# A change to a kernel

A Trainium2 kernel in raw Bass. Each change is traced through the code before it is run; then its result is given, and at the end why.

## The inputs

From the reference program:

~~~python
D_MODEL = 1024
BATCH = 1
SEQ = 512
DEPTH = 1
MLSTM_HEADS = 4
MLSTM_HEAD_DIM = D_MODEL // MLSTM_HEADS
MLSTM_WIDTH = MLSTM_HEADS * MLSTM_HEAD_DIM
MLSTM_CONV = 4
MLSTM_CHUNK = 128
ATTN_GROUPS = ((128, 1), (512, 4), (2048, 16))
ATTN_HEADS_PER_GROUP = 8
ATTN_HEAD_DIM = 64
ATTN_N_GROUPS = len(ATTN_GROUPS)
ATTN_HEADS = ATTN_N_GROUPS * ATTN_HEADS_PER_GROUP
ATTN_WIDTH = ATTN_HEADS * ATTN_HEAD_DIM
ATTN_OUT = ATTN_HEADS_PER_GROUP * ATTN_HEAD_DIM
ATTN_BLOCK = 128
N_BUCKETS = 32
MAX_DISTANCE = 2048
D_FF = -(-8 * D_MODEL // (3 * 256)) * 256
EPS = 1e-6
IN_SIZES = (MLSTM_WIDTH, MLSTM_WIDTH, MLSTM_WIDTH, 2 * MLSTM_HEADS, MLSTM_WIDTH,
            ATTN_WIDTH, ATTN_WIDTH, ATTN_WIDTH, 2 * D_MODEL)
IN_WIDTH = sum(IN_SIZES)
GLA_HEADS = 4
GLA_DK = 128
GLA_DV = 256
GLA_GATE_RANK = 16
GLA_TAU = 16.0
GLA_CHUNK = 64
NSA_HEADS = 8
NSA_GROUPS = 2
NSA_REP = NSA_HEADS // NSA_GROUPS
NSA_DH = 64
NSA_CMP_LEN = 32
NSA_CMP_STRIDE = 16
NSA_SLC_LEN = 64
def setup_inputs(seed=0):
    out = dict(first_inputs(seed))
    for name, value in second_inputs(seed + 1).items():
        if name != "x":
            out[name + "_2"] = value
    return out
def setup_inputs(seed=0):
    import zlib
    import numpy as np
    out = dict(_drawn_inputs(seed))
    spreads = {}
    factors = {'conv_b': 5.586, 'mlstm_norm_g': 4.632, 'nsa_cmp_pe_k_2': 29.98, 'norm_ffn_g': 3.435}
    for name, (base, spread) in spreads.items():
        noise = np.random.default_rng([zlib.crc32(name.encode()), seed]).standard_normal(out[name].shape)
        drawn = base * np.exp(spread * noise) if base else spread * noise
        out[name] = jnp.asarray(drawn.astype(out[name].dtype))
    for name, factor in factors.items():
        out[name] = (out[name] * factor).astype(out[name].dtype)
    return out
~~~

## The kernel

This version passes the check below. Parts that the changes do not touch are left out, as marked.

~~~python
import numpy as np
import concourse.bass as bass
from concourse import mybir
from contextlib import ExitStack
D = 1024
S = 512
DFF = 2816
NR = 3
NW = 3
FFN_PARTS = [(0, 8), (8, 16), (16, 22)]
EPS = 1e-6
NEG = -1e30
# ... lines 13 to 27 left out
def unit_order():
    u = []
    def add(name, j, k0=0, k=8):
        u.append((name, j, k0, k))
    def ffn(sfx):
        for a, b in FFN_PARTS:
            for t in range(a, b):
                add("gate" + sfx, t)
                add("up" + sfx, t)
# ... lines 37 to 61 left out
    for j in range(8):
        add("pb", j, 0, 4)
    for j in range(8):
# ... lines 65 to 79 stand in the diff
    for j in range(8):
        add("mg", j)
        add("pg", j)
# ... lines 83 to 92 left out
class Queue:
# ... lines 94 to 106 left out
    def op(self, fn, *tokens):
        self.wait(*tokens)
        self.n += 1
        self.items.append((fn, self.sem, 1))
        return (self.sem, self.n)
# ... lines 112 to 119 left out
    def last(self):
        return (self.sem, self.n) if self.n else None
# ... lines 122 to 132 left out
def build(nc, xT_d, wst_d, con_d, col_d, relb_d, oh_d, wa2_d, w2_d, out_d, scr_d):
# ... lines 134 to 138 left out
    AX = mybir.AxisListType.X
    ctx = ExitStack()
    with ctx:
# ... lines 142 to 147 left out
        HH = sb("HH", [128, 8, 512], r32)
        HL = sb("HL", [128, 8, 512], r32)
        AH = sb("AH", [128, 8, 512], r32)
        AL = sb("AL", [128, 8, 512], r32)
# ... lines 152 to 156 left out
        AR = sb("AR", [128, ARN])
        PS = ctx.enter_context(nc.psum_tensor("PS", [128, 8, 512], f32))
        PE = Queue(sem("s_pe"))
        AC = Queue(sem("s_act"))
        DV = Queue(sem("s_dve"))
        GP = Queue(sem("s_pool"))
# ... lines 163 to 172 left out
        V, A, T, G = nc.vector, nc.scalar, nc.tensor, nc.gpsimd
        RB = sb("RB", [128, 512])[:, :]
        VT = sb("VT", [128, 512])
        GT = sb("GT", [128, 96])
        RC = sb("RC", [128, 16])
        HX, AX_ = (HH, HL), (AH, AL)
# ... lines 179 to 195 left out
        def act(out, in_, func, *tok, **kw):
            return AC.op(lambda: A.activation(out, in_, func, **kw), *tok)
        def acopy(out, in_, *tok, scale=1.0):
            return AC.op(lambda: A.activation(out, in_, ACT.Copy, scale=scale), *tok)
        def tt(out, a, b, op, *tok):
            return DV.op(lambda: V.tensor_tensor(out, a, b, op), *tok)
        def ts(out, a, s1, s2, op0, op1, *tok):
            return DV.op(lambda: V.tensor_scalar(out, a, s1, s2, op0, op1), *tok)
        def stt(out, a, s, b, op0, op1, *tok):
            return DV.op(lambda: V.scalar_tensor_tensor(out=out, in0=a, scalar=s, in1=b, op0=op0, op1=op1), *tok)
        def ptt(out, a, b, op, *tok):
            return GP.op(lambda: G.tensor_tensor(out, a, b, op), *tok)
        def vcopy(out, in_, *tok):
            return DV.op(lambda: V.tensor_copy(out, in_), *tok)
# ... lines 210 to 215 left out
        free = [None] * 8
# ... lines 217 to 223 left out
        PR = Ring([0, 1])
        TR = Ring([5, 6])
        SB = [2, 3, 4]
        OB = 7
# ... lines 228 to 250 left out
        def split_next():
# ... lines 252 to 259 left out
            gone = used.get(i - NW)
            th = acopy(hi, raw, loaded[i], gone)
            low = ptt if i % 2 and order[i][0] in BUSY_DVE else tt
            tl = low(lo, raw, f(hi), ALU.subtract, loaded[i], th, gone)
            split_done.append([th, tl])
            load_more()
        def open_unit(key):
# ... lines 267 to 269 left out
            while len(split_done) < min(i + NW, len(order)) and len(split_done) - NW < len(used):
                split_next()
            return i
        class Filler:
# ... lines 274 to 276 left out
            def step(self):
                while self.gens:
# ... lines 279 to 281 left out
                    except StopIteration:
                        self.gens.pop(0)
            def __call__(self, w=1):
                self.acc += w * self.total / self.points
                while self.done < int(self.acc + 1e-6):
                    self.step()
                    self.done += 1
# ... lines 289 to 301 stand in the diff
                for g in list(gens):
                    try:
                        next(g)
                    except StopIteration:
                        gens.remove(g)
        def run(gen):
            try:
                while True:
                    next(gen)
            except StopIteration as e:
                return e.value
        def proj(*a):
            return run(gproj(*a))
        def gproj(name, j, X, xtok, k0=0, nk=8):
            i = open_unit((name, j, k0, nk))
            b, fr = PR.take()
            XH, XL = X
# ... lines 319 to 324 stand in the diff
                t = mm(PS[:, b, :], wl, XH[:, k, :], False, k == nk - 1, inc=(k == nk - 1))
                if k % 2 and k < nk - 1:
                    if k == nk // 2 - 1:
                        flush()
                    yield
# ... lines 330 to 335 stand in the diff
        def split_from(bank_or_sb, XH, XL, j, *tok):
            th = acopy(XH[:, j, :], bank_or_sb, *tok)
            tl = tt(XL[:, j, :], bank_or_sb, f(XH[:, j, :]), ALU.subtract, th, *tok)
            return [th, tl]
        s_col = AC.dma(lambda: nc.scalar.dma_start(COL[:, :], col_d), d_col)
# ... lines 341 to 347 left out
        def mark(name):
            PE.items.append((name, 'mark', 0))
        def fence():
            F = [PE.last(), AC.last(), DV.last(), GP.last()]
            GP.wait(*F)
            AC.wait(*F)
            DV.wait(*F)
            return F
        class Stats:
            def __init__(self, sq, acc):
                self.sq, self.acc, self.n, self.last, self.t, self.rest = sq, acc, 0, [None, None], None, None
            def add(self, src, *tok, scale=1.0):
                q = self.n % 2
                dst = self.acc if self.n == 0 else self.sq[q]
                t1 = act(dst, src, ACT.Square, *tok, self.last[q], scale=scale)
                if self.n == 7:
                    self.rest = (dst, t1)
                else:
                    self.t = t1 if self.n == 0 else ptt(self.acc, self.acc, dst, ALU.add, t1, self.t)
                    self.last[q] = None if self.n == 0 else self.t
                self.n += 1
                return t1
            def fold(self):
                b, fr = TR.take()
                for q in range(4):
                    mm(PS[:, b, q:q + 1], self.acc[:, q * 128:(q + 1) * 128], con("mean", 0, 1), True, False,
                       self.t, fr, s_c)
                    t = mm(PS[:, b, q:q + 1], self.rest[0][:, q * 128:(q + 1) * 128], con("mean", 0, 1), False, True,
                           self.rest[1], inc=(q == 3))
                return b, t
        RBT = [None]
        def broadcast(dst, c, *tok, gone=None):
            b, fr = TR.take()
            for q in range(4):
                x = c[:, q:q + 1]
                x = bass.AP(x.tensor, x.offset, [list(x.ap[0]), [0, 128]])
                t = mm(PS[:, b, q * 128:(q + 1) * 128], x, ident(), True, True, *tok, fr, s_c, inc=(q == 3))
            free[b] = acopy(dst, PS[:, b, :], t, gone)
            return free[b]
# ... lines 387 to 392 stand in the diff
            te = broadcast(RB if dst is None else dst, RC[:, 0:4], t, gone=list(tok))
            if dst is None:
                RBT[0] = te
            return te
        def power(dst, src, scale, *tok, n=1):
            t = GP.op(lambda: G.tensor_scalar(dst, src, scale, EPS, ALU.mult, ALU.add), *tok)
            return ptt(dst, dst, col("nhalf", 0, n=n), ALU.pow, t)
        def scaled(dst, b, t, *tok, p0=0, p1=128, scale=None):
            if scale is None:
                return tt(dst, PS[p0:p1, b, :], RB[p0:p1, :], ALU.mult, t, RBT[0], *tok)
            return stt(dst, PS[p0:p1, b, :], scale, RB[p0:p1, :], ALU.mult, ALU.mult, t, RBT[0], *tok)
        def operand(j, src, g, X, *tok):
            th = act(X[0][:, j, :], src, ACT.Copy, *tok, scale=g)
            tl = stt(X[1][:, j, :], src, g, f(X[0][:, j, :]), ALU.mult, ALU.subtract, th, *tok)
            return [th, tl]
        st0 = Stats([AR[:, 0:512], AR[:, 512:1024]], AR[:, 1024:1536])
        GG = COL[:, COLS["pre2"]:COLS["pre2"] + 8]
        AC.wait(s_col)
        DV.wait(s_col)
        GP.wait(s_col)
        tgg = tt(GG, COL[:, COLS["final_g"]:COLS["final_g"] + 8], COL[:, COLS["pre2"]:COLS["pre2"] + 8], ALU.mult)
        htok = []
        for j in range(8):
            htok.append(operand(j, XT[:, j, :], col("mix_g", j), HX, xtok[j]))
            st0.add(XT[:, j, :], xtok[j])
            if j in (1, 3):
# ... lines 419 to 425 stand in the diff
        hk = [ar(1024), ar(1024)]
        hv = [ar(1028), ar(1028)]
        so = ar(1024)
# ... lines 429 to 434 left out
        WT = ar(1280)
# ... lines 436 to 439 left out
        g4 = [ar(512) for _ in range(4)]
# ... lines 441 to 443 left out
        def conv(name, h, j):
            b, t = yield from gproj(name, 2 * h + j, HX, htok)
            c = (0 if name == "qm" else 8) + 2 * h + j
            dst = (hq if name == "qm" else hk)[h % 2][:, j * 512:(j + 1) * 512]
            t1 = scaled(xc[:, 4:516], b, t, conv_free[0])
            free[b] = t1
            t2 = DV.op(lambda: V.memset(xc[:, 0:4], 0.0), conv_free[0])
            t3 = ts(yc, xc[:, 1:513], col("conv_w", 4 * c), col("conv_b", c), ALU.mult, ALU.add, t1, t2, conv_free[1])
            for q in range(1, 4):
                t3 = stt(yc, xc[:, 1 + q:513 + q], col("conv_w", 4 * c + q), yc, ALU.mult, ALU.add, t3)
            conv_free[0] = t3
            t4 = act(th_, yc, ACT.Tanh, t3, conv_free[1], scale=0.5)
            def end():
                mq[(h, name, j)] = conv_free[1] = stt(dst, th_, 1.0, yc, ALU.add, ALU.mult, t4, last_att.get(h - 2))
            pending.append(end)
# ... lines 459 to 467 left out
        def vproj(h, j):
# ... lines 469 to 471 left out
            def end():
                x, y = to_tokens(yf, hv[h % 2].rearrange("p (t e) -> p t e", t=4)[:, :, j * 128:(j + 1) * 128], t1,
                                 last_att.get(h - 2))
                vt_free[0] = x
                mq[(h, "vm", j)] = y
            pending.append(end)
            yield
        def sig_tile(done, dst, b, t, *tok):
            t0 = scaled(dst, b, t, *tok)
            free[b] = t0
            t1 = act(dst, dst, ACT.Tanh, t0, scale=0.5)
            pending.append(lambda: done(ts(dst, dst, 0.5, 0.5, ALU.mult, ALU.add, t1)))
        so_free = [None, None]
        def oproj(h, j):
            b, t = yield from gproj("om", 2 * h + j, HX, htok)
# ... lines 487 to 495 left out
        def pair_units(hp, tmp, tmpfree):
            sl = SLOT[hp % 2]
            def one(g, kind):
                b, t = yield from gproj(("qa", "ka", "va")[kind], 4 * g + hp, HX, htok)
                o = (3 * g + kind) * 512
                gone = pair_last.get(hp - 2)
                if kind < 2:
                    tk = scaled(sl[:, o:o + 512], b, t, gone, scale=0.125 if kind == 0 else None)
                    free[b] = tk
                else:
                    t1 = scaled(tmp, b, t, tmpfree[0])
                    free[b] = t1
                    def end():
                        x, tk = to_tokens(tmp, sl[:, o:o + 512].rearrange("p (t e) -> p t e", t=4), t1, gone)
                        tmpfree[0] = x
                        pair_tok[hp].append(tk)
                    pending.append(end)
                if kind < 2:
                    pair_tok.setdefault(hp, []).append(tk)
# ... lines 515 to 522 stand in the diff
            t1 = scaled(r[0], b, t, p0=0, p1=4)
            t2 = scaled(r[1], b, t, p0=32, p1=36)
            free[b] = t2
            t1 = ts(r[0], r[0], col("bif", 0, 0, 4), None, ALU.add, ALU.bypass, t1)
            t2 = ts(r[1], r[1], col("bif", 1, 0, 4), None, ALU.add, ALU.bypass, t2)
            t3 = stt(r[2], r[1], -1.0, r[1], ALU.mult, ALU.max, t2)
            t4 = act(r[2], r[2], ACT.Exp, t3, scale=-1.0)
            t5 = act(r[2], r[2], ACT.Ln, t4, bias=col("one", 0, 0, 4))
            t7 = DV.op(lambda: V.memset(r[3], 1.0))
            yield
            yield
            yield
            t6 = stt(r[1], r[1], 0.0, r[2], ALU.min, ALU.subtract, t5, t2)
            t8 = DV.op(lambda: V.tensor_tensor_scan(r[2], r[3], r[1], 0.0, ALU.mult, ALU.add), t6, t7)
            gtk["a"] = tt(r[0], r[0], r[2], ALU.subtract, t8)
            gtk["M"] = DV.op(lambda: V.tensor_tensor_scan(r[1], r[3], r[0], 0.0, ALU.mult, ALU.max), gtk["a"])
            t11 = tt(r[2], r[2], r[1], ALU.add, gtk["M"])
# ... lines 540 to 549 stand in the diff
            tp(PS[:, b, 4 * s:4 * s + 4], r[0][:, s * 128:(s + 1) * 128], ident(4), t9, fr)
            tc = tp(PS[:, b, 16 + 4 * s:20 + 4 * s], r[2][:, s * 128:(s + 1) * 128], ident(4), t12, inc=(s == 3))
        tcol = vcopy(acol, PS[:, b, 0:16], tc)
        tcol = vcopy(ecol, PS[:, b, 16:32], tc)
        free[b] = tcol
        ar = Arena(0)
        SP.wait(GP.last(), AC.last(), DV.last())
        DV.wait(GP.last())
# ... lines 558 to 560 left out
        t1 = DV.op(lambda: V.memset(tab[32:33, :], NEG))
        tv = []
        for g in range(3):
            for a, n in ((0, 512), (512, 128)):
                b, fr = TR.take()
                tm = mm(PS[0:24, b, 0:n], tab[0:33, :], oh[0:33, g * 640 + a:g * 640 + a + n], True, True,
                        t0, t1, fr, inc=True)
                free[b] = acopy(vecs[0:24, g * 640 + a:g * 640 + a + n], PS[0:24, b, 0:n], tm)
                tv = free[b]
        tvec = SP.dma(lambda: nc.sync.dma_start(scr_d.rearrange("g h i -> h g i"),
                                                vecs[0:24, :].rearrange("p (g i) -> p g i", g=3)), d_vec, tv)
        AC.wait(tvec)
# ... lines 573 to 578 stand in the diff
        hm_free = [None]
        yf_free = [None]
        ya = VT[:, :]
        for h in range(4):
            units = [oproj(h, j) for j in (0, 1)]
            units += head_units(h + 1) if h < 3 else pair_units(0, ptmp, conv_free)
            filler = Filler(units, 16)
# ... lines 586 to 593 left out
            for s in range(4):
# ... lines 595 to 600 left out
                E = Et[s % 2]
                t1 = tt(Md, Mb[:, s * 128:(s + 1) * 128], con("big"), ALU.add, tmb, e_free[0])
                t2 = act(E[:, 0:128], Md, ACT.Exp, t1, tcol, e_free[s % 2], scale=-1.0,
# ... lines 604 to 606 left out
                if n > 128:
                    t2 = act(E[:, 128:n], Mb[:, (s + 1) * 128:512], ACT.Exp, tmb, scale=-1.0,
                             bias=acol[:, 4 * s + h:4 * s + h + 1])
                t3 = stt(WT[:, wo[s]:wo[s] + n], PS[:, b, 0:n], 1.0 / 64.0, E[:, 0:n], ALU.mult, ALU.mult, t, t2,
                         wt_free[0])
                e_free = [t3, t3]
                free[b] = t3
                tw.append(t3)
                filler()
                DV.wait(md_free)
# ... lines 617 to 625 left out
            for t_ in range(4):
# ... lines 627 to 636 left out
                t2 = DV.op(lambda d=d: V.reciprocal(d, d), t1)
                hmv = hm[:, t_ * 256:(t_ + 1) * 256]
                t3 = AC.op(lambda hmv=hmv, b=b, d=d: A.activation(hmv, PS[:, b, 0:256], ACT.Copy, scale=d),
                           t2, hm_free[0])
                free[b] = t3
                st6 = stat[:, 8 + 6 * t_:14 + 6 * t_]
                t4 = DV.op(lambda hmv=hmv, st6=st6: V.bn_stats(st6, hmv), t3)
                mv = stat[:, 32 + 2 * t_:34 + 2 * t_]
                t5 = DV.op(lambda mv=mv, st6=st6: V.bn_aggr(mv, st6), t4)
                hmt.append(t5)
                if t_ == 2:
                    t3p = power(rs[:, 0:3], var[:, 0:3], 1.0, hmt[2], n=3)
                if t_ == 3:
# ... lines 650 to 656 left out
            for j in (0, 1):
                b, fr = TR.take()
                for t_ in range(4):
                    t = tp(PS[:, b, t_ * 128:(t_ + 1) * 128], hm[:, t_ * 256 + j * 128:t_ * 256 + j * 128 + 128],
                           ident(), t2, fr, inc=(t_ == 3))
                t3 = stt(ya, PS[:, b, :], col("mnorm", 2 * h + j), so[:, j * 512:(j + 1) * 512], ALU.mult, ALU.mult,
                         t, mq[(h, "om", j)], yf_free[0])
                free[b] = t3
                so_free[j] = t3
                t4 = split_from(ya, AH, AL, 2 * h + j, t3)
                yf_free[0] = t4
                ya_tok[2 * h + j] = t4
                hm_free[0] = t
                filler()
            filler.drain()
# ... lines 672 to 677 stand in the diff
        BI = [ar(1280), ar(1280)]
        SS = [ar(1280), ar(1280)]
        PT = ar(1280)
# ... lines 681 to 700 left out
        for j in range(8):
            b, t = proj("ga", j, HX, htok)
            st_ = []
            sig_tile(st_.append, sgt, b, t, sg_free)
            b, t = proj("pa", j, AX_, ya_tok)
            t2 = tt(MG3[:, j, :], sgt, PS[:, b, :], ALU.mult, t, st_)
            free[b] = t2
# ... lines 708 to 713 stand in the diff
        yb_tok = [None] * 4
        sc_free = [None, None]
        def att_a(it):
# ... lines 717 to 720 left out
            W = 128 * (n + 1)
# ... lines 722 to 730 left out
        def att_s(it, toks):
# ... lines 732 to 734 left out
            W = 128 * (n + 1)
# ... lines 736 to 738 left out
            t1 = tt(Sx[:, 0:2 * W].rearrange("p (g k) -> p g k", g=2), PS[:, SB[0]:SB[0] + 2, 0:W],
                    rev(bi, W - 1, W, (512, 2)), ALU.add, toks[1], bias_tok[h], ss_free[par])
            free[SB[0]] = free[SB[1]] = t1
            t2 = tt(Sx[:, 2 * W:2 * W + W0], PS[:, SB[2], 0:W0], rev(bi, 1024 + W0 - 1, W0), ALU.add, toks[2])
# ... lines 743 to 748 left out
            N = 2 * W + W0
            t3 = DV.op(lambda: V.tensor_reduce(nm, Sx[:, 0:N], AX, ALU.max, negate=True), t1, t2, sc_free[par])
# ... lines 751 to 793 left out
        def run_pair(hp, units):
            items = [(hp, i, n) for i in (0, 1) for n in ORD_N]
            fill = Filler(units, 26)
# ... lines 797 to 819 left out
        def gbu(j):
            b, t = yield from gproj("gb", j, HX, htok)
            sig_tile(lambda x: gtok.__setitem__(j, x), gb3[:, j, :], b, t, pair_last[2])
# ... lines 823 to 828 stand in the diff
            t1 = tt(gb3[:, j, :], gb3[:, j, :], PS[:, b, :], ALU.mult, t, gtok[j])
            free[b] = t1
            t2 = tt(MG3[:, j, :], MG3[:, j, :], gb3[:, j, :], ALU.add, t1, mtok[j])
# ... lines 832 to 834 left out
        nst = Stats([SS[0][:, 0:512], SS[0][:, 512:1024]], SS[1][:, 0:512])
        GP.wait(DV.last(), AC.last(), PE.last())
        htok = []
        for j in range(8):
            b, t = proj("out", j, HX, mt)
            t1 = tt(XT[:, j, :], XT[:, j, :], PS[:, b, :], ALU.add, t)
            free[b] = t1
            xtok.append(t1)
# ... lines 843 to 849 stand in the diff
            sr = [ar(512), ar(512)]
            pf = [ar(512), ar(512)]
            sgf, srf, pff = [None, None], [None, None], [None, None]
            down_done = ydone
            out = list(dtok)
            for a, e in FFN_PARTS:
                tk = []
                def gate(t_):
                    q = t_ % 2
                    b, t = yield from gproj("gate" + sfx, t_, X, htok)
                    t1 = scaled(sg[q], b, t, sgf[q])
                    free[b] = t1
                    t2 = act(sg[q], sg[q], ACT.Silu, t1)
                    sgf[q] = srf[q] = ptt(sr[q], sg[q], RB, ALU.mult, t2, RBT[0], pff[q])
                    yield
                def up(t_):
                    q = t_ % 2
                    b, t = yield from gproj("up" + sfx, t_, X, htok)
                    t2 = tt(pf[q], sr[q], PS[:, b, :], ALU.mult, t, srf[q], pff[q])
                    free[b] = t2
                    t3 = split_from(pf[q], Y[0], Y[1], t_ - a, t2, down_done)
# ... lines 871 to 882 stand in the diff
                    if accumulate or a > 0:
                        out[j] = tt(dst3[:, j, :], dst3[:, j, :], PS[:, b, :], ALU.add, t, out[j])
                    else:
                        out[j] = vcopy(dst3[:, j, :], PS[:, b, :], t)
# ... lines 887 to 894 left out
        R1 = VT[:, :]
        htok2, sqt = [], []
        fence()
        def end1(j, t, up_done):
            htok2.append(operand(j, XT[:, j, :], GG[:, j:j + 1], AX_, t, up_done, tgg))
            nst1.add(XT[:, j, :], t)
            sqt.append(nst2.add(XT[:, j, :], t, scale=col("final_g", j)))
        xtok = ffn("", AX_, HX, htok, arF, XT, xtok, True, out_done, end1)
        def two_norms():
            r1, r2, r12 = RC[:, 0:4], RC[:, 4:8], RC[:, 8:12]
            b, tm = nst1.fold()
            free[b], t1 = inverse_root(r1, PS[:, b, 0:4], tm)
            b, tm = nst2.fold()
            t = tt(r2, PS[:, b, 0:4], r1, ALU.mult, tm, t1)
# ... lines 909 to 919 stand in the diff
        SP.wait(*F)
        mark("norms2")
        ar = Arena(0)
        EB, ENB, EKD = [ar(512), ar(512)], [ar(512), ar(512)], [ar(512), ar(512)]
        BLK = [AR[:, 0:992], AR[:, 1024:2016]]
        NQ = [ar(512) for _ in range(4)]
        NKC, NVC, NKS, NKW, NVS, NVW = [ar(512) for _ in range(6)]
# ... lines 927 to 930 left out
        gv = [ar(1024), ar(1024)]
        kd, vtm = ar(512), ar(512)
        rr = ar(1024)
# ... lines 934 to 938 left out
        th2 = ar(512)
        wa2 = ar(512)
        alr = ar(512)
        dec = ar(32)
        reset = ar(512)
# ... lines 944 to 949 left out
        t_rs = DV.op(lambda: V.memset(reset, 1.0))
        t_rs = DV.op(lambda: V.memset(reset.rearrange("p (n c) -> p n c", c=64)[:, :, 0:1], 0.0), t_rs)
        t_at0 = DV.op(lambda: V.memset(attn, 0.0))
        gq = {}
# ... lines 954 to 956 left out
        small = {}
        XO = AX_
        def small_unit():
            b, t = yield from gproj("small2", 0, XO, htok)
            small["a"] = scaled(alr[0:16, :], b, t, p0=0, p1=16)
            t1 = scaled(gts[0:24, :], b, t, p0=32, p1=56)
            free[b] = t1
            t2 = act(gts[0:24, :], gts[0:24, :], ACT.Tanh, t1, scale=0.5)
            def end():
                b, fr = TR.take()
                for n in range(4):
                    t = tp(PS[:, b, 24 * n:24 * n + 24], gts[0:24, n * 128:(n + 1) * 128], ident(24), t2, fr,
                           inc=(n == 3))
                small["g"] = ts(GT[:, :], PS[:, b, 0:96], 0.5, 0.5, ALU.mult, ALU.add, t)
                free[b] = small["g"]
                kd_free[0] = t
            pending.append(end)
            yield
        def decays(h):
            b, fr = TR.take()
            gone = gq.get((h - 2, "k"))
# ... lines 978 to 1002 stand in the diff
                b, t = yield from gproj("gq", h, XO, htok)
                gq[(h, 0)] = free[b] = stt(qe[h % 2], PS[:, b, :], float(128 ** -0.5), EB[h % 2], ALU.mult, ALU.mult,
                                           t, small[("eb", h)], g_last[h - 2])
            elif what == 1:
                b, t = yield from gproj("gk", h, XO, htok)
                gq[(h, 1)] = tt(ke[h % 2], PS[:, b, :], ENB[h % 2], ALU.mult, t, small[("enb", h)], g_last[h - 2])
                t2 = tt(kd, PS[:, b, :], EKD[h % 2], ALU.mult, small[("ekd", h)], kd_free[0])
                free[b] = gq[(h, "k")] = t2
                def end():
                    x, gq[(h, 2)] = to_tokens(kd, kdt[h % 2].rearrange("p (t e) -> p t e", t=4), t2, g_last[h - 2])
                    kd_free[0] = x
                pending.append(end)
            else:
                j = what - 2
                b, t = yield from gproj("gv", 2 * h + j, XO, htok)
                t1 = scaled(vtm, b, t, vt_free[0])
                free[b] = t1
                def end():
                    x, gq[(h, 3 + j)] = to_tokens(vtm, gv[h % 2].rearrange("p (t e) -> p t e", t=4)
# ... lines 1022 to 1039 stand in the diff
            b, t = yield from gproj(name, i, XO, htok)
            if name == "nq":
                ntok[("nq", i)] = free[b] = scaled(NQ[i], b, t, scale=0.125)
            elif name in ("vs", "vw"):
                t1 = scaled(vtm, b, t, vt_free[0])
                free[b] = t1
                def end():
                    x, ntok[name] = to_tokens(vtm, {"vs": NVS, "vw": NVW}[name].rearrange("p (t e) -> p t e", t=4), t1)
                    vt_free[0] = x
                pending.append(end)
            else:
                ntok[name] = free[b] = scaled({"kc": NKC, "vc": NVC, "ks": NKS, "kw": NKW}[name], b, t)
            yield
        def compress_blocks(c):
# ... lines 1054 to 1057 left out
            ntok[("blk", c)] = tt(BLK[c].rearrange("p (l n) -> p l n", l=32), win, peb, ALU.add,
                                  ntok[("kc", "vc")[c]], gq[(3, 0)], gq[(3, 1)], gq[(3, "k")])
            return
            yield
        def compress_1(c):
            b, fr = PR.take()
# ... lines 1064 to 1073 left out
            t2 = act(x_, PS[:, b, 0:31], ACT.Tanh, t, scale=0.5)
            t3 = ts(x_, x_, 0.5, 0.5, ALU.mult, ALU.add, t2)
            free[b] = ntok[("hid", c)] = tt(h_, x_, PS[:, b, 0:31], ALU.mult, t3)
        def compress_2(c):
            h_ = hid[:, 32 * c:32 * c + 31]
            b, fr = TR.take()
            if c == 0:
                t = mm(PS[:, b, 0:31], w2s[:, 0:128], h_, True, True, ntok[("hid", 0)], tw2, fr, inc=True)
                ntok["kcT"] = free[b] = vcopy(kcT[:, 0:31], PS[:, b, 0:31], t)
            else:
                t = mm(PS[0:31, b, 0:128], h_, w2s[:, 128:256], True, True, ntok[("hid", 1)], tw2, fr, inc=True)
                ntok["vcs"] = free[b] = vcopy(vcs[0:31, :], PS[0:31, b, 0:128], t)
            return
# ... lines 1087 to 1098 stand in the diff
        att_free = [t_at0]
        st_free = [None, None]
        on_free = [None]
        yg_tok = [None] * 8
# ... lines 1103 to 1109 stand in the diff
                units += [nsa_unit("kc", 0), nsa_unit("vc", 0), compress_blocks(0), compress_blocks(1),
                          compress_1(0)]
                units += [nsa_unit("nq", i) for i in range(4)] + [compress_1(1), compress_2(0)]
                units += [nsa_unit(n, 0) for n in ("ks", "kw", "vs", "vw")] + [compress_2(1)]
            fill = Filler(units, 19)
            q_, k_, kt_, v_ = qe[h % 2], ke[h % 2], kdt[h % 2], gv[h % 2]
            v3 = v_.rearrange("p (t e) -> p t e", t=4)
            b = SB[0]
            for n in range(8):
                pb, T_ = 64 * (n % 2), n // 2
                t = mm(PS[pb:pb + 64, b, T_ * 64:T_ * 64 + 64], k_[:, n * 64:n * 64 + 64], q_[:, n * 64:n * 64 + 64],
                       True, True, gq[(h, 0)], gq[(h, 1)], free[b], inc=(n == 7))
            mask3 = bass.AP(glam.tensor, glam.offset, [list(glam.ap[0]), [0, 4], [1, 64]])
            ta = DV.op(lambda b=b: V.copy_predicated(attn.rearrange("p (t c) -> p t c", t=4), mask3,
# ... lines 1124 to 1127 left out
            for T_ in range(4):
                ob = (OB, SB[0])[T_ % 2]
                up_ = {}
                for n in (2 * T_, 2 * T_ + 1):
# ... lines 1132 to 1135 left out
                    up_[n] = (ub, mm(PS[:, ub, 0:256], kt_[pb:pb + 64, T_ * 128:(T_ + 1) * 128], v3[pb:pb + 64, T_, :],
                                     True, True, gq[(h, 2)], gq[(h, 3)], gq[(h, 4)], free[ub], inc=True))
# ... lines 1138 to 1167 left out
            t3 = scale_o()
            fill(3)
            for j in (0, 1):
# ... lines 1171 to 1178 left out
                t5 = split_from(yf, HH, HL, 2 * h + j, t4, down_done)
# ... lines 1180 to 1194 left out
        SS = [ar(1056), ar(1056)]
# ... lines 1196 to 1223 left out
        def nsa_a(it):
# ... lines 1225 to 1228 left out
            W = 128 * (n + 1)
# ... lines 1230 to 1234 left out
        def nsa_s(it, tb_, tc_):
            h, n = it
            par = ORD_N.index(n) % 2
            W = 128 * (n + 1)
# ... lines 1239 to 1249 left out
            t3 = DV.op(lambda: V.tensor_reduce(nm[:, 1:3], Sx[:, 0:2 * W].rearrange("p (g k) -> p g k", g=2), AX,
                                               ALU.max, negate=True), t1, sc_free[par])
            t3 = DV.op(lambda: V.tensor_reduce(nm[:, 0:1], Sc, AX, ALU.max, negate=True), t2)
# ... lines 1253 to 1257 left out
        def nsa_b(it, tS, info, fill, softmax):
# ... lines 1259 to 1261 left out
            W = 128 * (n + 1)
            g_ = h // 4
            Sc = Sx[:, 1024:1055]
            t5 = tt(Sc, Sc, con("m01", 31 * n, 31 * n + 31), ALU.mult, tS)
            tl, ev = transposes(Sx, 2 * (n + 1), tS, lambda: None, 1)
            b, fr = TR.take()
            tl = tp(PS[0:31, b, 0:128], Sc, ident(), t5, fr, inc=True)
            e2 = free[b] = acopy(PT[0:31, 1024:1152], PS[0:31, b, 0:128], tl, pt_free[0])
            ss_free[par] = tl
            t6 = DV.op(lambda: V.reciprocal(l, l), tS)
            t6 = tt(l, l, GT[:, 24 * n + 3 * h:24 * n + 3 * h + 3], ALU.mult, t6, tg2)
# ... lines 1273 to 1284 left out
            t7 = ts(y, PS[:, OB, 0:64], l[:, 0:1], None, ALU.mult, ALU.bypass, t, t6)
            t7 = stt(y, PS[:, OB, 64:128], l[:, 1:2], y, ALU.mult, ALU.add, t7)
            t7 = stt(y, PS[:, OB, 128:192], l[:, 2:3], y, ALU.mult, ALU.add, t7)
            free[OB] = t7
            sc_free[par] = t7
            return t7, nxt
# ... lines 1291 to 1293 left out
        for m, it in enumerate(items):
            fill()
            cur = nxt
            sm = nsa_a(items[m + 1]) if m + 1 < len(items) else None
            fill()
# ... lines 1299 to 1304 stand in the diff
            b, fr = TR.take()
            for n in range(4):
                t = tp(PS[:, b, n * 128:(n + 1) * 128], yb3[:, n, j * 128:(j + 1) * 128], ident(), t7, fr,
# ... lines 1308 to 1312 left out
        for j in range(8):
            b, t = proj("pn", j, HX, yn_tok, 0, 4)
            t1 = tt(SN3[:, j, :], SN3[:, j, :], PS[:, b, :], ALU.mult, t, stok[j])
            free[b] = t1
            t2 = tt(MG3[:, j, :], MG3[:, j, :], SN3[:, j, :], ALU.add, t1, mtok[j])
            mt.append(split_from(MG3[:, j, :], AH, AL, j, t2, pg_done))
        pn_done = last_unit[0]
        def post(name, src3, stats, ar, then, both=()):
            te = rms(stats, R1, DV.last(), GP.last())
            tmp = [ar(512), ar(512)]
            last = [None, None]
            for j in range(9):
                if j < 8:
                    t = stt(tmp[j % 2], src3[:, j, :], col(name, j), R1, ALU.mult, ALU.mult, te, last[j % 2])
                if j:
                    then(j - 1, last[(j - 1) % 2])
                if j < 8:
                    add = tt if j in both else ptt
                    last[j % 2] = add(XT[:, j, :], XT[:, j, :], tmp[j % 2], ALU.add, t, xtok[j])
        ar = Arena(0)
        ost = Stats([ar(512), ar(512)], ar(512))
        F = [PE.last()]
# ... lines 1335 to 1337 left out
        ost.last = [F, F]
        AC.wait(F)
        GP.wait(F)
        for j in range(8):
            b, t = proj("out2", j, AX_, mt)
            free[b] = vcopy(OT[:, j, :], PS[:, b, :], ost.add(PS[:, b, :], t), mt[7])
        out2_done = last_unit[0]
        htok, sqt = [], []
        def then2(j, t):
            htok.append(operand(j, XT[:, j, :], col("fpre2", j), HX, t, pn_done))
# ... lines 1348 to 1350 left out
        def squares():
            b, fr = TR.take()
            for j in range(8):
                for q in range(4):
                    t = mm(PS[:, b, q:q + 1], SN3[:, j, q * 128:(q + 1) * 128], con("mean", 0, 1), j + q == 0, j + q == 10,
                           sqt[j], fr, inc=(j == 7 and q == 3))
# ... lines 1357 to 1363 stand in the diff
        fst = Stats([ar(512), ar(512)], ar(512))
        def end2(j, t, up_done):
            fst.add(OT[:, j, :], t)
        ffn("2", HX, AX_, htok, ar, OT, [None] * 8, False, out2_done, end2, squares())
# ... lines 1368 to 1377 left out
        def _(eng):
            SP.replay(eng)
        @block.scalar
        def _(eng):
            AC.replay(eng)
        @block.gpsimd
        def _(eng):
            GP.replay(eng)
        @block.vector
        def _(eng):
            DV.replay(eng)
        @block.tensor
        def _(eng):
            PE.replay(eng)
def constant_tables():
# ... lines 1393 to 1401 left out
    end = 16 * np.arange(31) + 31
# ... lines 1403 to 1452 left out
    for i, (name, j, k0, nk) in enumerate(order):
# ... lines 1454 to 1518 left out
~~~

## The check

Each version is built for the chip and then run in the instruction-level simulator with its race detector on. The run must end, and the outputs must be finite and agree with the reference within bounds. A version can fail by a data race, a semaphore race, a deadlock, NaN or inf, wrong values, a read of memory that it has not written, or a refusal by the build. The simulator fills memory that was never written with NaN and refuses most reads of bytes that still belong to an earlier tile.

## Change 1, to the kernel above

~~~diff
--- before.py
+++ after.py
@@ -65,15 +65,18 @@
         add("out", j)
     ffn("")
     add("small2", 0)
-    def ghead(h):
-        for n, j in (("gv", 2 * h), ("gv", 2 * h + 1), ("gq", h), ("gk", h)):
+    for h in range(4):
+        if h != 1:
+            gr = [("gr", 2 * h), ("gr", 2 * h + 1)]
+        if h == 0:
+            g = [("gv", 0), ("gv", 1)] + gr + [("gq", 0), ("gk", 0)]
+        else:
+            g = [("gr", 2 * h - 2), ("gr", 2 * h - 1)] if h > 1 else []
+            g += [("gv", 2 * h), ("gv", 2 * h + 1), ("gq", h), ("gk", h)]
+        for n, j in g:
             add(n, j)
-    ghead(0)
-    for h in range(4):
-        add("gr", 2 * h)
-        add("gr", 2 * h + 1)
-        if h < 3:
-            ghead(h + 1)
+    add("gr", 6)
+    add("gr", 7)
     for n in ("kc", "vc", "w1k", "nq", "w1v", "ks", "kw", "vs", "vw"):
         for i in range(4 if n in ("nq", "w1k", "w1v") else 1):
             add(n, i)
@@ -289,13 +292,16 @@
             def drain(self):
                 while self.gens:
                     self.step()
-                flush()
+                flush(True)
         last_unit = [None]
         pending = []
         hooks = []
-        def flush():
-            while pending:
+        def flush(all_=False):
+            n = len(pending)
+            for _ in range(n):
                 pending.pop(0)()
+            if all_ and pending:
+                flush(True)
         def together(*gens):
             gens = list(gens)
             while gens:
@@ -319,6 +325,8 @@
             PE.wait(fr, split_done[i])
             t = None
             for k in range(nk):
+                if k == nk - 2 and len(hooks) == 2:
+                    hooks.pop(0)()
                 wh, wl = WH[:, i % NW, k * 128:(k + 1) * 128], WL[:, i % NW, k * 128:(k + 1) * 128]
                 mm(PS[:, b, :], wh, XH[:, k, :], k == 0, False, xtok[k])
                 mm(PS[:, b, :], wh, XL[:, k, :], False, False)
@@ -330,6 +338,8 @@
             used[i] = t
             last_unit[0] = t
             flush()
+            if hooks:
+                yield
             while hooks:
                 hooks.pop(0)()
             return b, t
@@ -387,6 +397,14 @@
         def inverse_root(c, src, *tok):
             t = ts(c, src, EPS, None, ALU.add, ALU.bypass, *tok)
             return t, ptt(c, c, col("nhalf", 0, n=4), ALU.pow, t)
+        def norm_hooks(stats, *gone):
+            tr = [None]
+            def one():
+                b, tm = stats.fold()
+                free[b], tr[0] = inverse_root(RC[:, 0:4], PS[:, b, 0:4], tm, PE.last())
+            def two():
+                RBT[0] = broadcast(RB, RC[:, 0:4], tr[0], gone=[DV.last(), GP.last()])
+            return [one, two]
         def rms(stats, dst=None, *tok):
             b, tm = stats.fold()
             free[b], t = inverse_root(RC[:, 0:4], PS[:, b, 0:4], tm, PE.last())
@@ -419,7 +437,7 @@
                 split_next()
         AC.wait(s_c)
         DV.wait(s_c)
-        hooks.append(lambda: rms(st0))
+        hooks.extend(norm_hooks(st0))
         SLOT = [AR[:, 4608 * i:4608 * (i + 1)] for i in range(2)]
         ar = Arena(4608)
         hq = [ar(1024), ar(1024)]
@@ -515,8 +533,11 @@
                 yield
             return [one(g, k) for g in range(3) for k in range(3)]
         hu = head_units(0)
-        together(hu[0], hu[1])
-        b_if, t_if = proj("if", 0, HX, htok)
+        PR.banks = [0, 1, 2, 3]
+        if_ = []
+        def if_unit():
+            if_.extend((yield from gproj("if", 0, HX, htok)))
+        together(hu[0], hu[1], if_unit())
         r = [x[0:4, :] for x in g4]
         gtk = {}
         def gates(b, t):
@@ -540,10 +561,10 @@
             gtk["e"] = act(r[2], r[2], ACT.Exp, t11, scale=-1.0)
         tone = [DV.op(lambda i=i: V.memset(hv[i][:, :].rearrange("p (t e) -> p t e", t=4)[:, :, 256:257], 1.0))
                 for i in range(2)][-1]
-        together(gates(b_if, t_if), hu[2])
+        together(gates(*if_), hu[2])
         for u in hu[3:]:
             run(u)
-        flush()
+        flush(True)
         t9, tM, t12 = gtk["a"], gtk["M"], gtk["e"]
         b, fr = TR.take()
         for s in range(4):
@@ -573,6 +594,7 @@
         DV.wait(tvec)
         ya_tok = [None] * 8
         mark("gates+h0")
+        PR.banks = [0, 1]
         mb_free = [None]
         e_free = [None, None]
         wt_free = [None]
@@ -672,6 +694,7 @@
         F = fence()
         SP.wait(*F)
         mark("mlstm")
+        PR.banks = [0, 1, 2, 3]
         ar = Arena(9216)
         MG = ar(4096)
         MG3 = MG.rearrange("p (j t) -> p j t", j=8)
@@ -708,6 +731,7 @@
             sg_free = t2
             mtok.append(t2)
         mark("ga/pa")
+        PR.banks = [0, 1]
         ss_free = [sg_free, None]
         pt_free = [None]
         yb_free = [None]
@@ -823,6 +847,7 @@
             yield
         run_pair(3, [gbu(j) for j in range(8)])
         mark("attn1")
+        PR.banks = [0, 1, 2, 3]
         mt = []
         for j in range(8):
             b, t = proj("pb", j, AX_, yb_tok, 0, 4)
@@ -843,7 +868,7 @@
             htok.append(operand(j, XT[:, j, :], col("ffn_g", j), AX_, t1, pb_done))
             nst.add(XT[:, j, :], t1)
         out_done = last_unit[0]
-        hooks.append(lambda: rms(nst, None, DV.last()))
+        hooks.extend(norm_hooks(nst))
         mark("pb/out")
         def ffn(sfx, X, Y, htok, ar, dst3, dtok, accumulate, ydone, finished, first=None):
             sg = [ar(512), ar(512)]
@@ -871,12 +896,12 @@
                     pff[q] = t3
                     tk.append(t3)
                     yield
-                for t_ in range(a, e):
-                    if t_ == 0:
-                        together(*([first] if first else []), gate(t_), up(t_))
-                    else:
-                        run(gate(t_))
-                        run(up(t_))
+                rest = [u(t_) for t_ in range(a, e) for u in (gate, up)]
+                if a == 0:
+                    together(*([first] if first else []), *rest[0:3])
+                    rest = rest[3:]
+                for u in rest:
+                    run(u)
                 up_done = last_unit[0]
                 for j in range(8):
                     b, t = proj("down" + sfx, j, Y, tk, a, e - a)
@@ -909,11 +934,13 @@
             free[b] = t
             t = tt(r2, r2, r1, ALU.mult, t)
             t = inverse_root(r2, r2, t)[1]
-            t = tt(r12, r1, r2, ALU.mult, t)
-            RBT[0] = broadcast(RB, r12, t, gone=[DV.last(), GP.last()])
-            r1t[0] = broadcast(R1, r1, t1)
-        r1t = [None]
-        hooks.append(two_norms)
+            t12[0] = tt(r12, r1, r2, ALU.mult, t)
+            r1t[0] = t1
+        def spread():
+            RBT[0] = broadcast(RB, RC[:, 8:12], t12[0], gone=[DV.last(), GP.last()])
+            r1t[0] = broadcast(R1, RC[:, 0:4], r1t[0])
+        r1t, t12 = [None], [None]
+        hooks.extend([two_norms, spread])
         htok = htok2
         down_done = last_unit[0]
         F = fence()
@@ -978,25 +1005,29 @@
             t = mm(PS[:, b, :], wa2[0:16, h * 128:(h + 1) * 128], alr[0:16, :], True, True, t0, small["a"], fr,
                    inc=True)
             z, e, w = EB[h % 2], ENB[h % 2], EKD[h % 2]
+            w3 = w.rearrange("p (n c) -> p n c", c=64)
             t3 = ts(z, PS[:, b, :], col("balpha", h), None, ALU.add, ALU.bypass, t, gone)
             free[b] = t3
             t4 = stt(e, z, -1.0, z, ALU.mult, ALU.max, t3)
             t5 = act(e, e, ACT.Exp, t4, scale=-1.0)
             t5 = act(e, e, ACT.Ln, t5, bias=col("one"))
-            yield
-            t6 = stt(z, z, 0.0, e, ALU.min, ALU.subtract, t5, t3)
-            t7 = DV.op(lambda: V.tensor_tensor_scan(w, reset, z, 0.0, ALU.mult, ALU.add), t6, t_rs)
-            t8 = act(z, w, ACT.Exp, t7, scale=1.0 / 16)
-            t9 = act(e, w, ACT.Exp, t7, scale=-1.0 / 16)
-            yield
-            td = vcopy(dec[:, 8 * h:8 * h + 8], z.rearrange("p (n c) -> p n c", c=64)[:, :, 63:64], t8)
-            w3 = w.rearrange("p (n c) -> p n c", c=64)
-            t10 = tt(w3, w3[:, :, 63:64].to_broadcast([128, 8, 64]), w3, ALU.subtract, t8, t9, t7)
-            t11 = act(w, w, ACT.Exp, t10, scale=1.0 / 16)
-            small[("eb", h)] = tt(z, z, RB, ALU.mult, t8, td, RBT[0])
-            small[("enb", h)] = tt(e, e, RB, ALU.mult, t9, RBT[0])
-            yield
-            small[("ekd", h)] = tt(w, w, RB, ALU.mult, t11, RBT[0])
+            def sums():
+                t6 = stt(z, z, 0.0, e, ALU.min, ALU.subtract, t5, t3)
+                t7 = DV.op(lambda: V.tensor_tensor_scan(w, reset, z, 0.0, ALU.mult, ALU.add), t6, t_rs)
+                t8 = act(z, w, ACT.Exp, t7, scale=1.0 / 16)
+                t9 = act(e, w, ACT.Exp, t7, scale=-1.0 / 16)
+                def scale():
+                    td = vcopy(dec[:, 8 * h:8 * h + 8], z.rearrange("p (n c) -> p n c", c=64)[:, :, 63:64], t8)
+                    t10 = tt(w3, w3[:, :, 63:64].to_broadcast([128, 8, 64]), w3, ALU.subtract, t8, t9, t7)
+                    t11 = act(w, w, ACT.Exp, t10, scale=1.0 / 16)
+                    small[("eb", h)] = tt(z, z, RB, ALU.mult, t8, td, RBT[0])
+                    small[("enb", h)] = tt(e, e, RB, ALU.mult, t9, RBT[0])
+                    def rest():
+                        small[("ekd", h)] = tt(w, w, RB, ALU.mult, t11, RBT[0])
+                    pending.append(rest)
+                pending.append(scale)
+            pending.append(sums)
+            return
             yield
         def gla_unit(h, what):
             if what == 0:
@@ -1022,18 +1053,6 @@
                                                   [:, :, j * 128:(j + 1) * 128], t1, g_last[h - 2])
                     vt_free[0] = x
                 pending.append(end)
-            yield
-        r_free = [None, None]
-        th_free = [None]
-        def gla_r(h, j):
-            b, t = yield from gproj("gr", 2 * h + j, XO, htok)
-            rj = rr[:, j * 512:(j + 1) * 512]
-            t0_ = scaled(rj, b, t, r_free[j])
-            free[b] = t0_
-            t1 = act(th2, rj, ACT.Tanh, t0_, th_free[0], scale=0.5)
-            def end():
-                gq[(h, "r", j)] = th_free[0] = stt(rj, th2, 1.0, rj, ALU.add, ALU.mult, t1)
-            pending.append(end)
             yield
         ntok = {}
         def nsa_unit(name, i):
@@ -1087,12 +1106,24 @@
             yield
         def gla_units(h):
             return [gla_unit(h, 2), gla_unit(h, 3), gla_unit(h, 0), gla_unit(h, 1)]
+        r_free = [None, None]
+        th_free = [None]
+        def gla_r(h, j):
+            b, t = yield from gproj("gr", 2 * h + j, XO, htok)
+            rj = rr[:, j * 512:(j + 1) * 512]
+            t0_ = scaled(rj, b, t, r_free[j])
+            free[b] = t0_
+            t1 = act(th2, rj, ACT.Tanh, t0_, th_free[0], scale=0.5)
+            def end():
+                gq[(h, "r", j)] = th_free[0] = stt(rj, th2, 1.0, rj, ALU.add, ALU.mult, t1)
+            pending.append(end)
+            yield
         gu = gla_units(0)
-        together(small_unit(), gu[0])
-        together(gu[1], decays(0))
-        for u in gu[2:]:
+        PR.banks = [0, 1, 2, 3]
+        together(small_unit(), gu[0], gu[1])
+        for u in [decays(0), gla_r(0, 0), gla_r(0, 1)] + gu[2:]:
             run(u)
-        flush()
+        flush(True)
         for j in range(8):
             xtok[j] = stt(XT[:, j, :], XT[:, j, :], col("final_g", j), R1, ALU.mult, ALU.mult, xtok[j], htok2[j],
                           r1t[0], sqt[j])
@@ -1103,7 +1134,8 @@
         yf_free = [None]
         glam = con("glam").bitcast(i32)
         for h in range(4):
-            units = [gla_r(h, j) for j in (0, 1)]
+            PR.banks = [0, 1]
+            units = [gla_r(h, j) for j in (0, 1)] if h else []
             if h < 3:
                 units += [decays(h + 1)] + gla_units(h + 1)
             else:
@@ -1299,6 +1331,7 @@
             t7, nxt = nsa_b(it, *cur, fill, sm)
         fill.drain()
         mark("nsa")
+        PR.banks = [0, 1, 2, 3]
         pg_done = last_unit[0]
         yn_tok = []
         for j in range(4):
@@ -1357,7 +1390,9 @@
                 if j % 2 and j < 7:
                     yield
             free[b], t = inverse_root(RC[:, 0:4], PS[:, b, 0:4], t)
-            RBT[0] = broadcast(RB, RC[:, 0:4], t, gone=[DV.last(), GP.last()])
+            def spread2():
+                RBT[0] = broadcast(RB, RC[:, 0:4], t, gone=[DV.last(), GP.last()])
+            hooks.append(spread2)
         mark("pn,out2,post")
         ar = Arena(0)
         OT = ar(4096).rearrange("p (j t) -> p j t", j=8)
~~~

### Trace

1. Hunks in order.
 - `unit_order`: the `gv`/`gr`/`gq`/`gk` sequence.
 - `flush(all_=False)`: runs only the entries pending at the call. `drain` uses `flush(True)`.
 - `gproj`: the first of two hooks moves to `k == nk - 2`; a new `if hooks: yield` follows the end `flush()`.
 - `norm_hooks`: fold/root and broadcast become two hooks, touching RC, RB and the TR banks 5 and 6. Used for `st0` and `nst`.
 - `if` joins `together(hu[0], hu[1], if_unit())`.
 - `PR.banks` switches between `[0, 1]` and `[0, 1, 2, 3]`.
 - `ffn`: the first three units run together.
 - `two_norms` is split with `spread`; new `t12` list.
 - `decays`: yields become pending callbacks on EB, ENB, EKD.
 - `gla_r` moves; the prologue becomes `together(small_unit(), gu[0], gu[1])`, then decays, gr, gq, gk.
 - `squares`: its broadcast becomes a hook.

2. Unit order. The new list gives small2, gv0, gv1, gr0, gr1, gq0, gk0; then gv2, gv3, gq1, gk1; then gr2, gr3, gv4, gv5, gq2, gk2; then gr4, gr5, gv6, gv7, gq3, gk3; then gr6, gr7. Consumption: prologue small, gv0, gv1, gr0, gr1, gq, gk; h=0 has no gr and takes head 1; h=1 takes gr2, gr3 and head 2; h=2 takes gr4, gr5 and head 3; h=3 takes gr6, gr7, then kc. These agree. For the FFN, `rest[0:3]` is gate0, up0, gate1, which also agrees.

3. Weight slots with three open units. With i units used, `open_unit` for i splits through i+2. For i+1 and i+2 the guard `len(split_done) - NW < len(used)` stops further splits, but entries i+1 and i+2 exist. NW is 3, so three open units fit.

4. Banks. Three open accumulations need three banks, and four are listed. The body of `Ring` is left out, so how it indexes a changed `banks` list cannot be seen. Later users of 2 and 3 such as `b = SB[0]` wait `free[b]`, and the projections set `free[b]` after their reads. The `att_a` waits are left out. Nothing printed contradicts the switch.

5. `norm_hooks`. `one` runs at k=6 of the first unit: fold in a TR bank, `ts` on RC waiting `tm` and `PE.last()`, then `pow`. `two` broadcasts, waiting `tr[0]`, with `gone=[DV.last(), GP.last()]` guarding RB. RBT is set before the first `scaled`, because the first generator resumes first. In `spread`, `t12[0]` covers r12 and `r1t[0]` covers r1. In `squares`, the appended hook makes the list length 1 before gate0 ends, so `spread2` runs on gate0's resume. These close.

6. `decays`. Callbacks run sums, scale, rest over three flushes. For h=0, gla_r(0,0) flushes at k=3 (sums) and at its end (scale), and gla_r(0,1) at k=3 (rest). All keys exist before gq reads `small[("eb", h)]`. For h+1 the two gv units provide the flushes. Name scoping closes too: t3 and t5 come from the outer function, t7, t8 and t9 from `sums`.

7. Does the new `yield` still let a unit's deferred `end` run before the next unit reuses its temporary? Trace `together(small_unit(), gu[0], gu[1])` with hooks `[two_norms, spread]`. gproj yields at k=1, 3, 5, so rounds 1 to 3 are matmuls. Round 4:
 - small: at k=6 pops `two_norms`, finishes k=7, `flush()`, one hook left, yields.
 - gu[0]: finishes, `flush()` with nothing pending, the hook is still there, yields.
 - gu[1]: the same, yields.

8. Round 5. small pops `spread`, scales, appends `end`, yields. gu[0] resumes after its yield, past its `flush()`: it emits `t1 = scaled(vtm, b, t, vt_free[0])`, appends its `end`, yields. gu[1] resumes, also past its flush: it emits `scaled(vtm, b, t, vt_free[0])`. But `vt_free[0] = x` is assigned only inside gu[0]'s `end`, which has not run; `together` calls no flush. So gv1 overwrites the single `vtm` tile before the transposes of gv0 have even been emitted.

9. Order in that place. gv1's write waits its matmul token, RBT[0] and a stale `vt_free[0]`. None follows gv0's `scaled`, so two VectorE writes of the same 512 columns have no wait between them. The Trainium skill says of VectorE that its drain is a start gap and not a visibility fence, and shows this for read-after-write; it does not say what holds for write-after-write. The transposes of gv0 come later, at the k=3 flush of gla_r(0,0), and wait only gv0's `t1` by name. The TR rotation (norms A, B; spread A, B; decays A; small's end B; gv0's end A) makes them wait decays' `t3`, which is later on VectorE than gv1's write. They therefore read gv1's data: both halves of head 0's values come from gv1. At minimum this is wrong.

10. The same question at the earlier site, `together(hu[0], hu[1], if_unit())` with the two `st0` hooks. In round 4 all three yield on the remaining hook, and in round 5 hu[0] and hu[1] emit back to back. The list in `head_units` is left out. If both are `conv`: the first emits `t4 = act(th_, yc, ACT.Tanh, t3, ...)` and defers `end`, which alone sets `conv_free[1]`. The second emits `ts(yc, ..., t1, t2, conv_free[1])` with the old value. It waits `conv_free[0]` (conv 0's last VectorE op), not t4. ScalarE reading yc and VectorE rewriting yc are then unordered: a cross-engine race. The deferred `stt` also reads the second unit's yc and th_. If both are `vproj`, yf is reused as vtm is in step 8, since `vt_free[0] = x` is set in that `end` too. A mixed pair would escape here and leave step 8.

11. Was that hazard covered before the diff? There, the second generator's `flush()` ran after the first had appended `end`, in the same round, since no yield stood between flush and return. The added `if hooks: yield` removes that protection.

12. FFN with three together: gate0 writes `sg[0]`, `sr[0]`; gate1 writes `sg[1]`, `sr[1]`; up0 waits `srf[0]`, set by gate0 directly. No deferred callback is involved, so this closes.

13. Weighing. The reuse of `vtm` before its deferred reader is certain and is not ordered by any token; the reuse of `yc` against ScalarE's read, if the first two head units are convolutions, is met first. Both are unordered accesses to SBUF. Wrong head values would follow if the detector accepted them. The forecast is a data race, with wrong values as the alternative.

Verdict before the run: it fails with a data race (chance of passing: 5 in 100).

### Result

The version failed with a data race.

~~~text
RaceCondition: Single-core race (core 0)
WRITE(AR) without proper synchronization with prior op READ(AR) which is Activation instruction #23, but this WRITE is only synchronized with Activation instructions through #22.
Prior Instruction I-1124 : ACT Activation wait:S[s_dve]>=18 out=[dt.float32@AR_set+12812:[[20288, 128], [1, 512]]] in=[dt.float32@AR_set+12300:[[20288, 128], [1, 512]], 0, 0.5, 0] func=ActivationFunctionType.Tanh  update:S[s_act]++1
Current Instruction I-3799 : DVE TensorScalarPtr wait:S[s_dve]>=20 out=[dt.float32@AR_set+12300:[[20288, 128], [1, 512]]] in=[dt.float32@AR_set+11785:[[20288, 128], [1, 512]], dt.float32@COL_set+12:[[222, 128], [1, 1]], dt.float32@COL_set+73:[[222, 128], [1, 1]]] op0=AluOpType.mult reverse0=False op1=AluOpType.add reverse1=False apply_transpose=False is_tensor_scalar_addr=False is_scalar_tensor_tensor=False is_tensor_tensor_scan=False negate_second_output=False  update:S[s_dve]++1
~~~

## Trying a fix

Step 10 found it: Activation #23, I-1124, is the first convolution's Tanh reading yc at AR 12300. The second's `ts(yc, ...)`, I-3799, waits s_dve 20 and Activation only through #22. Step 8's `vtm` reuse has the same origin: the new yield in `gproj` follows its `flush()`.

~~~diff
--- before.py
+++ after.py
@@ -341,4 +341,5 @@
             if hooks:
                 yield
+                flush()
             while hooks:
                 hooks.pop(0)()
~~~

Each unit resumed in round 5 now runs the previous unit's deferred `end` before it emits its own operations, so `conv_free[1]` and `vt_free[0]` are current at both sites. The callbacks take only TR banks and wait for work already emitted, so a deadlock is unlikely. The remaining risk is a hidden second fault, chiefly the left-out waits on banks 2 and 3 after the `PR.banks` switches. Chance of passing: 82 in 100.

The patched version passed the check.

The run confirms that the one line closes the race and that the bank switches, whose waits lie partly in left-out lines, pass the check; the patched version was not run on a chip. The patch cures the fault at its source. It gives up only the deferral of each `end` past the next unit's operations after the hook yield, which the reuse of `yc`, `th_` and `vtm` did not allow. No run tested the `vtm` site alone.

## Why change 1 failed

The rule comes from the code: the release tokens `conv_free[1]`, for `yc` and `th_`, and `vt_free[0]`, for `vtm`, are set only when the deferred callback runs. Before the change no yield stood between `flush()` and `return b, t`, so the first `end` was emitted before the second unit's writes.

A chip would be harmed. The Trainium skill's architecture page calls unsynchronised engine access to the same memory a real hazard. The late `stt` would also read the second conv's `yc` on any schedule.

The trace in hindsight. Step 10 decided it, steps 7 and 8 found the mechanism, and step 11 named the lost protection.

Step 10 was conditional, since `head_units` is left out. The message settles it: both units are convs. Step 4 rested on the left-out `Ring`; the patched version keeps the bank switches and passes.

The second fault, `vtm` overwritten before gv0's transposes are emitted, was not reached, because the conv race stopped the run. The patched version lacks it: gu[1]'s new `flush()` runs gu[0]'s `end` and sets `vt_free[0]` before gv1's `scaled`.

To carry over. When a yield is added between a flush of deferred callbacks and the code after it, run the interleaved generators by hand. Check that each callback that sets a buffer's release token is emitted before the next generator writes that buffer.
